# A change to a kernel

A Trainium2 kernel in Tile. Each change is traced through the code before it is run; then its result is given, and at the end why.

## The inputs

From the reference program:

~~~python
D_MODEL = 1024
BATCH = 1
SEQ = 256
DEPTH = 2
D_MLSTM = D_MODEL
N_MLSTM_HEADS = 4
MLSTM_HEAD_DIM = D_MLSTM // N_MLSTM_HEADS
D_CONV = D_MODEL
N_CONV_GROUPS = 8
D_MIX = D_MLSTM + D_CONV
D_IN_PROJ = 2 * D_MLSTM + 2 * D_CONV
MLSTM_CONV_K = 4
CONFORMER_CONV_K = 31
CHUNK = 128
D_FF = 4 * D_MODEL
N_ADA = 6
EPS = 1e-6
DEPTH_2 = 1
MEM_LEN = 256
RMS_EPS = 1e-6
NEG_INF = -1e30
FORCE = 1e6
POOL_WINDOWS = (2, 4, 8, 16)
POOL_GROUPS = len(POOL_WINDOWS)
POOL_GROUP_DIM = D_MODEL // 8
POOL_WIDTH = POOL_GROUPS * POOL_GROUP_DIM
NSA_HEADS = 16
NSA_KV_HEADS = 4
NSA_GROUP = NSA_HEADS // NSA_KV_HEADS
HEAD_DIM = 64
NSA_WIDTH = NSA_HEADS * HEAD_DIM
KV_WIDTH = NSA_KV_HEADS * HEAD_DIM
CMP_LEN = 32
CMP_STRIDE = 16
SEL_BLOCK = 64
N_SELECT = 16
WINDOW = 512
NSA_Q_BLOCK = 64
X_HEADS = 4
X_HEAD_DIM = 128
X_WIDTH = X_HEADS * X_HEAD_DIM
N_BUCKETS = 32
MAX_DISTANCE = 128
PEER_HEADS = 8
N_KEYS = 128
N_EXPERTS = N_KEYS * N_KEYS
PEER_QDIM = 256
PEER_HALF = PEER_QDIM // 2
def setup_inputs(seed=0):
    out = dict(first_inputs(seed))
    for name, value in second_inputs(seed + 1).items():
        if name != "x":
            out[name + "_2"] = value
    return out
def setup_inputs(seed=0):
    import zlib
    import numpy as np
    out = dict(_drawn_inputs(seed))
    spreads = {}
    factors = {'b_conv_m': 5.224,
     'g_mh': 3.716,
     'b_dw': 3.966,
     'g_cn': 2.967,
     'b_cn': 8.0,
     'pe_k_2': 64.0,
     'g_mem_2': 8.0,
     'g_ffn_2': 5.874,
     'rel_bias_2': 3.061,
     'pool_scale_2': 3.895}
    for name, (base, spread) in spreads.items():
        noise = np.random.default_rng([zlib.crc32(name.encode()), seed]).standard_normal(out[name].shape)
        drawn = base * np.exp(spread * noise) if base else spread * noise
        out[name] = __import__('jax').numpy.asarray(drawn.astype(out[name].dtype))
    for name, factor in factors.items():
        out[name] = (out[name] * factor).astype(out[name].dtype)
    return out
~~~

## The kernel

This version passes the check below. Parts that the changes do not touch are left out, as marked.

~~~python
import math
from contextlib import ExitStack
import concourse.bass as bass
import concourse.tile as tile
from concourse import mybir
from concourse._compat import with_exitstack
F32 = mybir.dt.float32
F32R = mybir.dt.float32r
U32 = mybir.dt.uint32
AF = mybir.ActivationFunctionType
OP = mybir.AluOpType
PSUM = bass.MemoryType.PSUM
P = 128
T = 256
D = 1024
KC = 8
L1 = 2
N_B = 101
STORE = 72
EPS = 1e-6
DV = 2
COLS = {}
NCOL = 0
def _cols(*entries):
    global NCOL
    for n, w in entries:
        COLS[n] = (NCOL, w)
        NCOL += w
_cols(("c", 8))
for _l in range(L1):
# ... lines 31 to 35 left out
    if _l == 0:
        EARLY = NCOL
_cols((("w_conv_m", 1), 32), (("w_dv", 1), 31 * DV), (("w_dw", 1), 32 * (8 - DV)), ("g_mix_2", 8),
      ("pool_scale_2", 4), ("g_mem_2", 8), ("g_ffn_2", 8), ("g_final_2", 8))
CONST = {}
NCONST = 0
# ... lines 42 to 44 left out
class Stream:
    RAW, HI, LO = 4, 4, 3
    def __init__(self, nc, pool):
        self.nc, self.pool = nc, pool
        self.units = []
        self.n_dma = self.n_hi = self.n_lo = self.n_use = 0
        self.raw, self.hi, self.lo = {}, {}, {}
        self.sub = nc.vector
    def add(self, ap):
        self.units.append(ap)
    def load(self):
        t = self.pool.tile([P, KC, P], F32, name="wraw", tag="wraw", bufs=self.RAW)
        self.nc.sync.dma_start(t, self.units[self.n_dma])
        self.raw[self.n_dma] = t
        self.n_dma += 1
    def pump(self, ahead=None):
        nc, n = self.nc, len(self.units)
        a_hi, a_lo = (self.HI, self.LO) if ahead is None else (ahead, ahead)
        while True:
            moved = False
            while self.n_dma < n and self.n_dma < self.n_lo + self.RAW:
                self.load()
                moved = True
            i = self.n_hi
            if i < self.n_dma and i < self.n_use + a_hi:
                self.hi[i] = self.pool.tile([P, KC, P], F32R, name="whi", tag="whi", bufs=self.HI)
                nc.scalar.copy(self.hi[i], self.raw[i])
                self.n_hi += 1
                moved = True
            i = self.n_lo
            if i < self.n_hi and i < self.n_use + a_lo:
                self.lo[i] = self.pool.tile([P, KC, P], F32R, name="wlo", tag="wlo", bufs=self.LO)
                self.sub.tensor_tensor(out=self.lo[i], in0=self.raw.pop(i), in1=self.hi[i].bitcast(F32),
                                       op=OP.subtract)
                self.n_lo += 1
                moved = True
            if not moved:
                break
    def next(self):
        self.pump()
        i = self.n_use
        assert i < self.n_lo
        self.n_use += 1
        return self.hi.pop(i), self.lo.pop(i)
@with_exitstack
def build(ctx: ExitStack, tc: tile.TileContext, A, out, stop=None):
    nc = tc.nc
    ctx.enter_context(tc.manual_schedule())
    ADA = 2.8
    ADV = 2.0
    VA = False
    VB = False
    VQ = 0
    BM = 1
    F = (4, 1, 4)
    B = (2, 5, 4, 3, 5, 1)
    V = (4, 1, 3, 4)
    PK = (0,)
    ORD = (1, 0, 2, 3)
    const = ctx.enter_context(tc.tile_pool(name="const", bufs=1))
    wp = ctx.enter_context(tc.tile_pool(name="wp", bufs=1))
    act = ctx.enter_context(tc.tile_pool(name="act", bufs=11))
    sm = ctx.enter_context(tc.tile_pool(name="sm", bufs=2))
    ps = ctx.enter_context(tc.tile_pool(name="ps", bufs=1, space=PSUM))
    dram = ctx.enter_context(tc.tile_pool(name="dram", bufs=1, space=bass.MemoryType.DRAM))
    b1_stack = ExitStack()
    b1 = b1_stack.enter_context(tc.tile_pool(name="b1", bufs=1))
    def big(name, shape=(P, KC, T), dt=F32):
        return act.tile(list(shape), dt, name=name, tag="act")
    def small(name, n=T, bufs=2):
        return sm.tile([P, n], F32, name=name, tag=name, bufs=bufs)
    def mm_bank():
        return ps.tile([P, 512], F32, name="mm", tag="mm", bufs=2)
    def aux_bank():
        return ps.tile([P, 512], F32, name="aux", tag="aux", bufs=2)
    def acc_bank():
        return ps.tile([P, 512], F32, name="acc", tag="acc", bufs=4)
    mm = nc.tensor.matmul
    sc = nc.scalar
    ve = nc.vector
    cols = [const.tile([P, n], F32, name=f"cols{i}") for i, n in enumerate((EARLY, NCOL - EARLY))]
    nc.sync.dma_start(cols[0], A["cols"][:, 0:EARLY])
    def col(name, l=None, i=0, n=1):
        o, w = COLS[(name, l)] if l is not None else COLS[name]
        t, o = (cols[0], o) if o < EARLY else (cols[1], o - EARLY)
        return t[:, o + i:o + i + n]
    x = const.tile([P, KC, T], F32, name="x")
    cst = const.tile([P, NCONST - P], F32, name="cst")
    ident = const.tile([P, P], F32, name="ident")
    nc.sync.dma_start(ident, A["cst"][:, 0:P])
    def load_x():
        nc.sync.dma_start(x, A["xT"])
    def load_consts():
        nc.sync.dma_start(cst, A["cst"][:, P:])
        nc.sync.dma_start(cols[1], A["cols"][:, EARLY:])
    def cc(name, i=0, n=None):
        o, w = CONST[name]
        return cst[:, o - P + i:o - P + i + (n or w)]
    eps = const.tile([P, 1], F32, name="eps")
    nc.gpsimd.memset(eps, EPS)
    ones = {}
    for d in (1, 128, 256):
        ones[d] = const.tile([P, P], F32, name=f"ones{d}")
        nc.gpsimd.memset(ones[d], 1.0 / d)
    table = [None]
    def tab(name):
        if table[0] != name:
            sc.preload_act_table_set(name)
            table[0] = name
    LNEXP, SILU, EXP = "natural_log_exp_and_others", "silu_and_others", "exp_and_others"
    GELU = "gelu_and_others"
    tables = {AF.Ln: (LNEXP,), AF.Exp: (EXP, LNEXP), AF.Tanh: (SILU, EXP, GELU), AF.Silu: (SILU,), AF.Gelu: (GELU,)}
    def actv(o, i, func, **kw):
        if func in tables and table[0] not in tables[func]:
            tab(tables[func][0])
        sc.activation(o, i, func, **kw)
    pending = []
    def flush():
        while pending:
            pending.pop(0)()
    def split_chunk(src, hi, lo):
        sc.copy(hi, src)
        pending.append(lambda: ve.tensor_tensor(out=lo, in0=src, in1=hi.bitcast(F32), op=OP.subtract))
    later = []
    def run_later():
        while later:
            later.pop(0)()
    bgq, fillq = [], []
    credit = [0.0]
    def bg(budget):
        credit[0] += budget
        while bgq and credit[0] > 0:
            try:
                credit[0] -= next(bgq[0]) or 1.0
            except StopIteration:
                bgq.pop(0)
        if not bgq:
            credit[0] = 0.0
    def fill(n):
        while n > 0 and fillq:
            try:
                next(fillq[0])
                n -= 1
            except StopIteration:
                fillq.pop(0)
    def finish(g):
        for _ in g:
            pass
    ws = Stream(nc, wp)
    def three(o, hi, lo, rhs, start, stop):
        xh, xl = rhs
        mm(o, hi, xh, start=start, stop=False)
        mm(o, hi, xl, start=False, stop=False)
        mm(o, lo, xh, start=False, stop=stop)
    def unit(rhs, o, start, stop):
        flush()
        hi, lo = ws.next()
        for k in range(KC):
            three(o, hi[:, k, :], lo[:, k, :], rhs[k], start and k == 0, stop and k == KC - 1)
            if k == 3:
                run_later()
    def unit_pair(rhs, outs):
        flush()
        w = [ws.next() for _ in outs]
        for k in range(KC):
            for o, (hi, lo) in zip(outs, w):
                three(o, hi[:, k, :], lo[:, k, :], rhs[k], k == 0, k == KC - 1)
            if k == 3:
                run_later()
    def pairs(hi, lo):
        return [(hi[:, k, :], lo[:, k, :]) for k in range(KC)]
    def sum_acc(o, sq, k):
        mm(o[:, :T], ones[1], sq, start=k == 0, stop=k == KC - 1)
    def rstd_of(o):
        r = small("rs_r")
        tab(LNEXP)
        actv(r, o[:, :T], AF.Ln, bias=eps, scale=1.0 / D)
        actv(r, r, AF.Exp, scale=-0.5)
        return r
    def sumsq(src):
        o = aux_bank()
        for k in range(KC):
            q = small("sq", bufs=2)
            actv(q, src[:, k, :], AF.Square)
            sum_acc(o, q, k)
        return o
    def modulated(src, o, scale, shift, pump=False):
        r = rstd_of(o)
        fill(F[2])
        hi, lo = big("h_h", dt=F32R), big("h_l", dt=F32R)
        for k in range(KC):
            t = small("ta", bufs=3)
            ve.scalar_tensor_tensor(out=t, in0=src[:, k, :], scalar=scale[:, k:k + 1], in1=r, op0=OP.mult, op1=OP.mult)
            flush()
            if shift is None:
                split_chunk(t, hi[:, k, :], lo[:, k, :])
            else:
                b = shift[:, k:k + 1]
                actv(hi[:, k, :], t, AF.Identity, bias=b)
                pending.append(lambda k=k, t=t, b=b: ve.scalar_tensor_tensor(
                    out=lo[:, k, :], in0=t, scalar=b, in1=hi[:, k, :].bitcast(F32), op0=OP.add, op1=OP.subtract))
            if pump and k < 2:
                ws.pump(k + 1)
            elif k in PK:
                ws.pump()
        return pairs(hi, lo)
    def premod(l, g, isc):
        s = b1.tile([P, KC], F32, name="premod", tag="premod", bufs=2)
        ve.scalar_tensor_tensor(out=s, in0=mods[l][:, isc * 8:isc * 8 + 8], scalar=1.0, in1=col(g, l, n=8),
                                op0=OP.add, op1=OP.mult)
        return s
    def gated(l, g, igt):
        s = b1.tile([P, KC], F32, name="gated", tag="gated", bufs=2)
        ve.tensor_tensor(out=s, in0=mods[l][:, igt * 8:igt * 8 + 8], in1=col(g, l, n=8), op=OP.mult)
        return s
    def sum_squares(o, so, k, st):
        if k == 0:
            st["acc"] = small("sqa", bufs=1)
            tab(LNEXP)
        q = st["acc"] if k == 0 else small("sq", bufs=2)
        actv(q, o, AF.Square)
        if 0 < k < 6:
            nc.gpsimd.tensor_tensor(out=st["acc"], in0=st["acc"], in1=q, op=OP.add)
        if k == 6:
            later.append(lambda: mm(so[:, :T], ones[1], q, start=True, stop=False))
            later.append(lambda: mm(so[:, :T], ones[1], st["acc"], start=False, stop=False))
        if k == 7:
            later.append(lambda: mm(so[:, :T], ones[1], q, start=False, stop=True))
    def evict_y(os, y, k, gcol, so, st):
        for i, o in enumerate(os):
            sum_squares(o, so, k + i, st)
        for i, o in enumerate(os):
            actv(y[:, k + i, :], o, AF.Identity, scale=gcol[:, k + i:k + i + 1])
    def residual(y, so):
        run_later()
        r = rstd_of(so)
        fill(F[0])
        o = aux_bank()
        for k in range(0, KC, 2):
            ts = [small("ta", bufs=3) for _ in range(2)]
            for i, t in enumerate(ts):
                ve.tensor_tensor(out=t, in0=y[:, k + i, :], in1=r, op=OP.mult)
            for i, t in enumerate(ts):
                ve.tensor_tensor(out=x[:, k + i, :], in0=x[:, k + i, :], in1=t, op=OP.add)
                q = small("sq", bufs=2)
                actv(q, x[:, k + i, :], AF.Square)
                sum_acc(o, q, k + i)
            fill(F[1] if k < 6 else 0)
        return o
    tab(SILU)
    csil = const.tile([P, KC], F32, name="csil")
    actv(csil, col("c", n=8), AF.Silu)
    crep = const.tile([P, KC, 32], F32, name="crep")
    ve.tensor_copy(crep, csil[:, :, None].to_broadcast([P, KC, 32]))
    mods = [const.tile([P, 48], F32, name=f"mod{l}") for l in range(L1)]
    def ada(l, part, bank, ahead, eng, vector=False, first=None):
        wt = {}
        def load(n, eng=eng):
            if n < 4:
                wt[n] = big("wada", (P, 2, D))
                eng.dma_start(wt[n], A["w_ada"][l, 2 * n * P:2 * (n + 1) * P, part * D:(part + 1) * D].rearrange(
                    "(a p) d -> p a d", a=2))
        for n in range(ahead):
            load(n, first or eng)
            if ahead == 4:
                yield
        yield ADA
        if vector:
            acc = big("wacc", (P, 2, D))[:, 0, :]
            for n in range(4):
                w = wt.pop(n)
                for a in range(2):
                    c = csil[:, 2 * n + a:2 * n + a + 1]
                    if n + a == 0:
                        ve.tensor_scalar(acc, w[:, a, :], c, None, op0=OP.mult)
                    else:
                        ve.scalar_tensor_tensor(out=acc, in0=w[:, a, :], scalar=c, in1=acc, op0=OP.mult, op1=OP.add)
                    if a:
                        load(n + ahead)
                    yield ADV
        o = bank()
        if vector:
            for g in range(4):
                mm(o[32 * g:32 * g + 32, 0:T], ones[1][:, 0:32], acc[:, g * T:(g + 1) * T], start=True, stop=True,
                   tile_position=(0, 32 * g))
            yield 1.0
        for n in () if vector else range(4):
            w = wt.pop(n)
            for a in range(2):
                for g in range(4):
                    mm(o[32 * g:32 * g + 32, 0:T], crep[:, 2 * n + a, :], w[:, a, g * T:(g + 1) * T],
                       start=n == 0 and a == 0, stop=n == 3 and a == 1, tile_position=(0, 32 * g))
            load(n + ahead)
            yield ADA
        row = b1.tile([P, 512], F32, name="wide", tag="wide", bufs=3)
        sc.copy(row[:, 0:T], o[:, 0:T])
        yield 1.0
        for b in range(2):
            nc.tensor.transpose(o[:, b * P:(b + 1) * P], row[:, b * P:(b + 1) * P], ident)
        m = mods[l][:, part * 8:(part + 1) * 8]
        src = o[:, 0:T].rearrange("p (b g r) -> p g b r", b=2, g=4)[:, :, :, 0]
        ve.tensor_tensor(out=m.rearrange("p (g b) -> p g b", b=2), in0=src,
                         in1=col("b_ada", l, part * 8, 8).rearrange("p (g b) -> p g b", b=2), op=OP.add)
        yield 1.0
    def ada_two(a, b):
        gens = [ada(*n, mm_bank, 4, nc.gpsimd) for n in (a, b)]
        for g in gens:
            for _ in range(5):
                next(g)
        yield
        for n in range(8):
            next(gens[n // 4])
            yield
        for n in range(4):
            next(gens[n % 2], None)
            yield
    rvd = dram.tile([16, 384], F32, name="rvd")
    def bias_rows():
        relx = b1.tile([33, 16], F32, name="relx")
        nc.gpsimd.memset(relx[32:33, :], -1e30)
        nc.sync.dma_start(relx[0:32, :], A["rel"])
        oh = b1.tile([P, 512], F32, name="wide", tag="wide", bufs=3)[0:33, 0:384]
        nc.sync.dma_start(oh, A["buckets"])
        def rest():
            o = mm_bank()
            mm(o[0:16, 0:384], relx, oh, start=True, stop=True)
            rv = b1.tile([P, 512], F32, name="wide", tag="wide", bufs=3)[0:16, 0:384]
            ve.tensor_copy(rv, o[0:16, 0:384])
            nc.gpsimd.dma_start(rvd, rv)
        later.append(rest)
    memo = {}
    def memory_prep():
# ... lines 377 to 390 left out
        for k in range(KC):
            t = small("tb", bufs=3)
            ve.scalar_tensor_tensor(out=t, in0=mt[:, k, :], scalar=col("g_mem_2", i=k), in1=r, op0=OP.mult, op1=OP.mult)
            flush()
            split_chunk(t, hi[:, k, :], lo[:, k, :])
# ... lines 396 to 400 left out
    def memory_keys():
        for c in range(4):
            o = mm_bank()
            hi, lo = ws.next()
            for k in range(KC):
                three(o[:, :T], hi[:, k, :], lo[:, k, :], memo["h"][k], k == 0, k == KC - 1)
                if k % 2:
                    yield
            sc.copy(memo["kv"][:, 0, c, :], o[:, :T])
    def memory_values():
        outs = [mm_bank(), mm_bank()]
        for _ in token_major(memo["h"], outs, 4, 512):
            yield
        for s in range(2):
            sc.copy(memo["kv"][:, 1, 2 * s:2 * s + 2, :].rearrange("p a b -> p (a b)"), outs[s])
    def token_major(rhs, outs, n_units, n):
        per = 1024 // n
        for u in range(n_units):
            hi, lo = ws.next()
            h2 = hi.rearrange("p a b -> p (a b)")
            l2 = lo.rearrange("p a b -> p (a b)")
            for s in range(2):
                for i in range(per):
# ... lines 424 to 426 left out
                    o = outs[s][:, 0:n]
                    mm(o, xh, wh, start=k == 0, stop=False)
                    mm(o, xh, wl, start=False, stop=False)
                    mm(o, xl, wh, start=False, stop=k == KC - 1)
                    if n == 512 or i % 2:
                        yield
    if stop is None or stop < 2:
        for l in range(L1 if stop is None else stop + 1):
            for u in range(54):
                ws.add(A["wA"][l, u])
            if l == 1 and stop is None:
                for u in range(4):
                    ws.add(A["wB"][u])
            for u in range(54, 118):
                ws.add(A["wA"][l, u])
    if stop is None or stop >= 2:
        for u in range(4 if stop is None else 0, N_B):
            ws.add(A["wB"][u])
        for j in range(STORE):
            ws.add(A["pu"][j])
        for j in range(P):
            if j + STORE < P:
                ws.add(A["pu"][j + STORE])
            ws.add(A["pv"][:, j, :].rearrange("i (c d) -> i c d", c=KC))
    apad = [b1.tile([P, 288], F32, name=f"apad{i}") for i in range(DV + 2)]
    xpad = [b1.tile([P, 3 + T], F32, name=f"xpad{i}") for i in range(3)]
    for t in apad + xpad:
        nc.gpsimd.memset(t, 0.0)
    cvd = [dram.tile([D, 288], F32, name=f"cvd{l}") for l in range(L1)]
    def layer(l, xo):
        h = modulated(x, xo, premod(l, "g_pre_mix", 1), mods[l][:, 0:8], l == 0)
        tab(SILU)
        wg = b1.tile([P, 24, 32], F32, name="wg", tag="wg", bufs=1)
        (nc.gpsimd if l else nc.sync).dma_start(wg, A["wg"][l])
        if l == 0:
            bgq.extend(ada(0, n, acc_bank, 2, nc.gpsimd, VA, sc if n == 2 else None) for n in (2, 3))
        win = {}
        order, normed = ORD, []
        load = [c for c2 in order for c in (2 * c2, 2 * c2 + 1) if c >= DV]
        cv = big("cv")
        wdv = b1.tile([P, DV, 31], F32, name="wdv", tag="wdv", bufs=1)
        ve.tensor_scalar(wdv.rearrange("p a b -> p (a b)"), col("w_dv", l, n=31 * DV), 0.5, None, op0=OP.mult)
        def conv_vector():
            for cs in [range(c, min(c + 2, DV)) for c in range(0, DV, 2)]:
                for c in cs:
                    actv(cv[:, c, :], apad[c][:, 0:T], AF.Identity, scale=wdv[:, c, 0:1], bias=col("b_dw", l, c))
                for k in range(1, 31):
                    for c in cs:
                        ve.scalar_tensor_tensor(out=cv[:, c, :], in0=apad[c][:, k:k + T], scalar=wdv[:, c, k:k + 1],
                                                in1=cv[:, c, :], op0=OP.mult, op1=OP.add)
                        yield
        cvg = conv_vector()
        def dv(n):
            for _ in range(n):
                if next(cvg, True):
                    break
        def conv_load():
            if not load:
                return
            c = load.pop(0)
            r = b1.tile([P, 4, 284], F32, name="cwin", tag="cwin", bufs=2)
            src = cvd[l][:, :]
            for j in range(4):
                nc.sync.dma_start(r[32 * j:32 * j + 32],
                                    bass.AP(tensor=src.tensor, offset=src.offset + c * P * 288 + j,
                                            ap=[[288, 32], [32 * 288, 4], [1, 284]]))
            t = b1.tile([P, 32, 32], F32, name="ctap", tag="ctap", bufs=2)
            nc.gpsimd.tensor_tensor(out=t, in0=col("w_dw", l, (c - DV) * 32, 32)[:, :, None].to_broadcast([P, 32, 32]),
                                    in1=cc("diag")[:, None, :].to_broadcast([P, 32, 32]), op=OP.mult)
            win[c] = (r, t)
        def conv31(c):
            o = aux_bank()
            r, t = win.pop(c)
            for k in range(8):
                for g in range(4):
                    mm(o[32 * g:32 * g + 32, 0:T], t[:, g * 8 + k, :], r[:, g, 4 * k:4 * k + T], start=k == 0,
                       stop=k == 7, tile_position=(0, 32 * g))
                if k % 2:
                    yield
            conv_load()
            actv(cv[:, c, :], o[:, 0:T], AF.Identity, bias=col("b_dw", l, c), scale=0.5)
        def conv_norm(c2):
            mu = aux_bank()
# ... lines 510 to 512 left out
            sq = b1.tile([P, 512], F32, name="wide", tag="wide", bufs=3)
# ... lines 514 to 516 left out
            s2 = b1.tile([P, 512], F32, name="wide", tag="wide", bufs=3)
            tab(LNEXP)
            actv(s2, mu, AF.Ln, bias=eps)
            actv(s2, s2, AF.Exp, scale=-0.5)
            ve.tensor_tensor(out=cp2, in0=cp2, in1=s2, op=OP.mult)
            normed.append(c2)
            yield
        for c in range(KC):
            bank = mm_bank if c else aux_bank
            ob, oa = bank(), bank()
            if c == 0:
# ... lines 528 to 547 left out
        def taps(c):
            t = small("ta", bufs=3)
            xm = xms.pop(c)
            actv(t, xm[:, 0:T], AF.Identity, scale=col("w_conv_m", l, c * 4), bias=col("b_conv_m", l, c))
            for k in range(1, 4):
                ve.scalar_tensor_tensor(out=t, in0=xm[:, k:k + T], scalar=col("w_conv_m", l, c * 4 + k), in1=t,
                                        op0=OP.mult, op1=OP.add)
            return t
        def conv4(c, t):
            xc = small("tb", bufs=3)
            actv(xc, t, AF.Silu)
            split_chunk(xc, xch[:, c, :], xcl[:, c, :])
        sz = big("sz")
        hg = b1.tile([P, KC], F32, name="hg", tag="hg", bufs=2)
# ... lines 562 to 597 left out
        vsum = b1.tile([P, 2, 4], F32, name="vsum", tag="vsum", bufs=1)
# ... lines 599 to 618 left out
        def transpose_v(c2):
            o = aux_bank()
            for j in range(2):
                c = 2 * c2 + j
                for s in range(2):
                    nc.tensor.transpose(o[:, j * T + s * P:j * T + (s + 1) * P],
                                        v[:, s, c // 2, (c % 2) * P:(c % 2 + 1) * P], ident)
            ve.tensor_copy(vT[:, 2 * c2:2 * c2 + 2, :].rearrange("p a b -> p (a b)"), o)
# ... lines 627 to 661 left out
        actv(ft, ft, AF.Exp, scale=-1.0)
# ... lines 663 to 666 left out
        def scores(hd):
            so = acc_bank()
            ss.append(so)
            for k in range(2):
                kc = hd * 2 + k
                mm(so[:, 0:T], kk[:, kc, 0:P], q[:, kc, :], start=k == 0, stop=k == 1)
            for k in range(2):
                kc = hd * 2 + k
                mm(so[:, T:384], kk[:, kc, P:], q[:, kc, P:], start=k == 0, stop=k == 1)
        for hd in range(4):
            scores(hd)
        ve.tensor_tensor(out=ft, in0=fg, in1=ft, op=OP.subtract)
        one_row = ones[1][:, 0:1].to_broadcast([P, T])
        ve.tensor_tensor_scan(bcum, one_row, ft, 0.0, op0=OP.mult, op1=OP.add)
        ve.tensor_tensor(out=rr, in0=ig, in1=bcum, op=OP.subtract)
# ... lines 682 to 685 left out
        ve.tensor_tensor_scan(mx, one_row, rr, 0.0, op0=OP.mult, op1=OP.max)
        negm = b1.tile([P, 512], F32, name="wide", tag="wide", bufs=3)[:, 0:384]
        ve.tensor_scalar(negm[:, 0:T], mx, -1.0, None, op0=OP.mult)
        ve.tensor_scalar(negm[:, T:], mx[:, P:], -1.0, None, op0=OP.mult)
        rc = b1.tile([P, 2, 4], F32, name="rc", tag="rc", bufs=1)
        ve.tensor_copy(rc, rT[:, 0:T].rearrange("p (s h r) -> p s h r", s=2, h=4)[:, :, :, 0])
        ve.tensor_tensor(out=emt, in0=bcum, in1=mx, op=OP.add)
        nv = b1.tile([P, 2, 4], F32, name="nv", tag="nv", bufs=1)
# ... lines 694 to 696 left out
        def weights(hd):
            wb = mm_bank()
            mm(wb[:, 0:384], cc("sel_b", hd * P, P), negm, start=True, stop=True)
            w = b1.tile([P, 384], F32, name="mw", tag="mw", bufs=2)
            tab(LNEXP)
            actv(w[:, 0:T], wb[:, 0:T], AF.Exp, bias=rc[:, 0, hd:hd + 1])
            actv(w[:, T:], wb[:, T:384], AF.Exp, bias=rc[:, 1, hd:hd + 1])
            for o in (0, T):
                nc.gpsimd.affine_select(w[:, o:o + P], w[:, o:o + P], pattern=[[1, P]], compare_op=OP.is_ge,
                                        fill=0.0, base=0, channel_multiplier=-1)
            wts.append(w)
        weights(0)
        actv(emt, emt, AF.Exp, scale=-1.0)
        den = mm_bank()
        nsb = big("nsb")
        for hd in range(4):
            for s in range(2):
                ve.tensor_scalar(v[:, s, hd, :], v[:, s, hd, :], nv[:, s, hd:hd + 1], None, op0=OP.add)
            sw = b1.tile([P, 384], F32, name="msw", tag="msw", bufs=2)
# ... lines 716 to 721 left out
            for e in range(2):
                mm(no[:, e * T:(e + 1) * T], v[:, 0, hd, e * P:(e + 1) * P], sw[:, 0:T], start=True, stop=False)
                mm(no[:, e * T + P:(e + 1) * T], v[:, 1, hd, e * P:(e + 1) * P], sw[:, T:], start=False, stop=True)
            mm(den[32 * hd:32 * hd + 32, 0:T], ones[1][:, 0:32], sw[:, 0:T], start=True, stop=False,
               tile_position=(0, 32 * hd))
            mm(den[32 * hd:32 * hd + 32, P:T], ones[1][:, 0:32], sw[:, T:], start=False, stop=True,
               tile_position=(0, 32 * hd))
            sq = b1.tile([P, 512], F32, name="wide", tag="wide", bufs=3)
# ... lines 730 to 737 left out
        ve.tensor_tensor(out=dd, in0=dd, in1=emt, op=OP.max)
        ve.scalar_tensor_tensor(out=dd, in0=dd, scalar=EPS, in1=dd, op0=OP.mult, op1=OP.mult)
        ve.tensor_tensor(out=vv, in0=den[:, T:], in1=dd, op=OP.add)
        ve.tensor_scalar(vv, vv, 1e18, None, op0=OP.min)
        tab(LNEXP)
        actv(vv, vv, AF.Ln)
        actv(vv, vv, AF.Exp, scale=-0.5)
        bg(B[4])
        hmh, hml = big("hm_h", dt=F32R), big("hm_l", dt=F32R)
# ... lines 747 to 759 left out
        tab(SILU)
        if l == 1 and stop is None:
            bgq.append(memory_prep())
        for m in range(KC):
            bg(1)
            while m // 2 not in normed:
                bg(1)
            unit(hm, yo[m], m % 2 == 0, False)
            actv(cv[:, m, :], cv[:, m, :], AF.Silu, bias=col("b_cn", l, m), scale=col("g_cn", l, m))
            split_chunk(cv[:, m, :], ah[:, m, :], al[:, m, :])
            bg(1)
        if l == 0:
            fillq.append(ada_two((0, 5), (1, 1)))
            fill(1)
        elif stop is None:
            fillq.append(memory_keys())
        gc = gated(l, "g_post_mix", 2)
        y = big("y")
        so = aux_bank()
        st = {}
        for m in range(KC):
            unit(pairs(ah, al), yo[m], False, m % 2 == 1)
            bg(1)
            if m % 2:
                evict_y((yo[m - 1], yo[m]), y, m - 1, gc, so, st)
        bg(1000)
        xo = residual(y, so)
        h = modulated(x, xo, premod(l, "g_pre_mlp", 4), mods[l][:, 24:32])
        fill(1000)
        accs = [acc_bank() for _ in range(4)]
        yo = [accs[m // 2][:, (m % 2) * T:(m % 2 + 1) * T] for m in range(KC)]
        so = None
        if l == 0 and stop is None:
            bgq.extend(ada(1, n, aux_bank, 2, nc.gpsimd, True) for n in (0, 4))
        elif l == 1:
            bgq.append(ada(1, 5, aux_bank, 2, nc.gpsimd, True))
        def square(c, o, fh, fl):
            r = small("ta", bufs=3)
            actv(r, o, AF.Relu)
            f = small("tb", bufs=3)
            actv(f, r, AF.Square)
            split_chunk(f, fh[:, c, :], fl[:, c, :])
        for kg in range(4):
            fh, fl = big("f_h", dt=F32R), big("f_l", dt=F32R)
            for c in range(KC):
                if kg == 0 and c < 2:
                    if c == 0:
                        o2 = [aux_bank()[:, :T] for _ in range(2)]
# ... lines 808 to 814 left out
            if kg == 3:
# ... lines 816 to 820 left out
                if l == 0:
                    fillq.append(ada_two((1, 2), (1, 3)))
                    fill(1)
                elif stop is None:
                    fillq.append(memory_values())
            for m in range(KC):
                unit(pairs(fh, fl), yo[m], kg == 0 and m % 2 == 0, kg == 3 and m % 2 == 1)
                bg(1)
                if kg == 3 and m % 2:
                    evict_y((yo[m - 1], yo[m]), y, m - 1, gc, so, st)
        return residual(y, so)
    if stop is None or stop < 2:
        parts = [ada(0, n, mm_bank, 4, nc.sync) for n in (1, 0)]
        for n in range(10):
            next(parts[n // 5])
            if n == 4:
                load_x()
            if n == 7:
                ws.load()
                ws.load()
        load_consts()
        bias_rows()
        ws.pump(0)
        xo = sumsq(x)
        for g in parts:
            finish(g)
        for l in range(L1):
            xo = layer(l, xo)
            fill(1000)
            if stop == l:
                break
    else:
        load_x()
        load_consts()
        bias_rows()
        xo = sumsq(x)
    b1_stack.close()
    if stop is not None and stop < 2:
        nc.sync.dma_start(out, x)
        return
    if stop is not None:
        finish(memory_prep())
        flush()
        finish(memory_keys())
        finish(memory_values())
    wk_stack = ctx.enter_context(ExitStack())
    wk = wk_stack.enter_context(tc.tile_pool(name="wk", bufs=1))
    wcmp = big("wcmp", (P, 2, 16, 64))
    nc.sync.dma_start(wcmp, A["wcmp"])
    pe = wk.tile([P, 2, 16], F32, name="pe")
    nc.sync.dma_start(pe, A["pe"])
    wgrp = wk.tile([P, 4, P], F32, name="wgrp")
    nc.sync.dma_start(wgrp, A["wgrp"])
    src = rvd[:, :]
    tzs = []
    for g2 in range(2):
        tz = big("tz", (P, KC, T))
        nc.sync.dma_start(tz, bass.AP(tensor=src.tensor, offset=src.offset + g2 * 8 * 384,
                                      ap=[[1, P], [384, 8], [1, T]]))
        tzs.append(tz)
    kcz = wk.tile([P, 4, 32], F32, name="kcz")
    nc.gpsimd.memset(kcz, 0.0)
    vcx = wk.tile([P, 2, 4, 32], F32, name="vcx")
    nc.gpsimd.memset(vcx, 0.0)
    vcr = wk.tile([P, 4, 4, 64], F32, name="vcr")
    nc.gpsimd.memset(vcr, 0.0)
    tcm = wk.tile([P, 2, 16, 32], F32, name="tcm")
    nc.gpsimd.memset(tcm, -1e30)
    up, *pa = [wk.tile([P, 16 + T], F32, name=f"up{i}") for i in range(3)]
    for t in (up, *pa):
        nc.gpsimd.memset(t[:, 0:16], 0.0)
    mkv = memo["kv"]
    h = modulated(x, xo, col("g_mix_2", n=8), None)
    tab(EXP)
    kz = big("kz", (P, 4, 512))
    nc.gpsimd.memset(kz, 0.0)
    def tokens(i, outs):
        tok = wk.tile([P, 4, T], F32, name="tok", tag="st", bufs=2)
        for c in range(2):
            for hf in range(2):
                r = slice(64 * hf, 64 * hf + 64)
                sc.copy(tok[0:64, 2 * c + hf, :], outs[c][r, :T])
                sc.copy(tok[64:128, 2 * c + hf, 0:T - 1], outs[c][r, 1:T])
        blk = wk.tile([P, 16, 4, 15], F32, name="blk", tag="pt", bufs=2)
        for l2 in range(0, 16, 8):
# ... lines 906 to 909 left out
    def compress(i, blk):
# ... lines 911 to 915 left out
        for gp in range(2):
            if i == 0:
                for hf in range(2):
                    r = slice(64 * hf, 64 * hf + 64)
                    ve.tensor_copy(kcz[r, 2 * gp + hf, 0:15], o[r, gp * 15:gp * 15 + 15])
            else:
                ve.tensor_copy(vcx[:, gp, :, 0:15], o[:, None, gp * 15:gp * 15 + 15].to_broadcast([P, 4, 15]))
    def spread_vc():
        tr = aux_bank()
        for gp in range(2):
            nc.tensor.transpose(tr[:, gp * P:(gp + 1) * P], vcx[:, gp].rearrange("p a b -> p (a b)"), ident)
        for r in range(4):
            b = slice(32 * r, 32 * r + 32)
            ve.tensor_copy(vcr[b, r].rearrange("p a b -> p (a b)"), tr[b, 0:T])
# ... lines 930 to 937 left out
    bgs = wk.tile([P, 2, 3, 16], F32, name="bgs")
    o = mm_bank()
    unit(h, o[:, :T], True, True)
    bgT = small("ta", bufs=3)
    actv(bgT, o[:, :T], AF.Tanh, scale=0.5)
    def spread_gates():
        tr = aux_bank()
        for t in range(2):
            nc.tensor.transpose(tr[:, t * P:(t + 1) * P], bgT[:, t * P:(t + 1) * P], ident)
        ve.tensor_scalar(bgs.rearrange("p t b h -> p t (b h)"),
                         tr[:, 0:T].rearrange("p (t n) -> p t n", t=2)[:, :, 0:48], 1.0, 0.5, op0=OP.add,
                         op1=OP.mult)
        ve.tensor_scalar(bgs[:, 0, 0, :], bgs[:, 0, 0, :], cc("has"), None, op0=OP.mult)
    later.append(spread_gates)
    q = big("q")
    for c in range(KC):
        o = mm_bank()
        unit(h, o[:, :T], True, True)
        actv(q[:, c, :], o[:, :T], AF.Copy, scale=0.125)
        if c == 0:
            later.append(lambda: compress(1, blk_v))
# ... lines 959 to 964 left out
    pct = wk.tile([P, 4, T], F32, name="pct")
    def cmp_steps(g):
# ... lines 967 to 977 left out
        p = wk.tile([P, 2, 4, 32], F32, name="pc", tag="pc", bufs=2)
        p3 = p.rearrange("p t r c -> p (t r) c")
        ve.tensor_tensor(out=p.rearrange("p t r c -> p t (r c)"), in0=tr[:, 0:T].rearrange("p (t n) -> p t n", t=2),
                         in1=tcm[:, :, 4 * g:4 * g + 4, :].rearrange("p t r c -> p t (r c)"), op=OP.add)
        m = wk.tile([P, 2, 4], F32, name="cm", tag="cm", bufs=2)
        m2 = m.rearrange("p t r -> p (t r)")
        ve.tensor_reduce(m2, p3, axis=mybir.AxisListType.X, op=OP.max)
        ve.tensor_tensor(out=p3, in0=p3, in1=m2[:, :, None].to_broadcast([P, 8, 32]), op=OP.subtract)
# ... lines 986 to 989 left out
        ve.tensor_tensor(out=m, in0=m, in1=bgs[:, :, 0, 4 * g:4 * g + 4], op=OP.mult)
        ve.tensor_tensor(out=p3, in0=p3, in1=m2[:, :, None].to_broadcast([P, 8, 32]), op=OP.mult)
# ... lines 992 to 997 left out
    def cmp_all():
        gens = [cmp_steps(g) for g in range(4)]
        for n in range(7):
            for g in range(3, -1, -1):
                if 0 <= n - g < 4:
                    next(gens[g])
            yield
# ... lines 1005 to 1020 left out
    def cross():
# ... lines 1022 to 1024 left out
        def c1(t, h2):
            if h2 == 0:
                ps_[t] = (wk.tile([P, 4, T], F32, name="xp", tag="st", bufs=2),
                          wk.tile([P, 4], F32, name="xm4", tag="xm4", bufs=2),
                          wk.tile([P, 4], F32, name="xf4", tag="xf4", bufs=2))
# ... lines 1030 to 1040 left out
        def c2(t):
            p, m, f = ps_[t]
            ve.reciprocal(f, f)
            for hd in range(4):
                ve.tensor_scalar(p[:, hd, :], p[:, hd, :], f[:, hd:hd + 1], None, op0=OP.mult)
        def c3(t, h2):
            p = ps_[t][0]
            tr = aux_bank()
            for j in range(2):
                for mb in range(2):
                    nc.tensor.transpose(tr[:, (j * 2 + mb) * P:(j * 2 + mb + 1) * P],
                                        p[:, 2 * h2 + j, mb * P:(mb + 1) * P], ident)
            sc.copy(pt[:, 2 * h2:2 * h2 + 2, :, t * P:(t + 1) * P].rearrange("p a b t -> p (a b) t"),
                    tr.rearrange("p (a t) -> p a t", a=4))
        def c4(hd):
            o = aux_bank()
            for mb in range(2):
                vv = mkv[:, 1].rearrange("p a b -> p (a b)")[:, mb * 512 + hd * P:mb * 512 + (hd + 1) * P]
                mm(o[:, 0:T], vv, pt[:, hd, mb, :], start=mb == 0, stop=mb == 1)
            split_chunk(o[:, 0:T], xo2[0][:, 0, hd, :], xo2[0][:, 1, hd, :])
# ... lines 1061 to 1081 left out
    vt = wk.tile([P, 2, 2, T], F32, name="vt")
# ... lines 1083 to 1092 left out
    def att_scores(u):
# ... lines 1094 to 1096 left out
        st = wk.tile([P, 2, 2, ns], F32, name="st", tag="st", bufs=2)
# ... lines 1098 to 1106 left out
        m = wk.tile([P, 2, 2], F32, name="sm4", tag="sm4", bufs=3)
        m4 = m.rearrange("p i b -> p (i b)")
        ve.tensor_reduce(m4, s4, axis=mybir.AxisListType.X, op=OP.max, negate=True)
        f = wk.tile([P, 2, 2], F32, name="sf4", tag="sf4", bufs=3)
# ... lines 1111 to 1114 left out
    def att_scale(u, st, f):
        g, tch, rp = u
        s4 = st.rearrange("p i b s -> p (i b) s")
        f4 = f.rearrange("p i b -> p (i b)")
        ve.reciprocal(f4, f4)
        hd = g * 4 + rp * 2
        ve.tensor_tensor(out=f, in0=f, in1=bgs[:, tch, 1:3, hd:hd + 2].rearrange("p b h -> p h b"), op=OP.mult)
        for n in range(4):
            ve.tensor_scalar(s4[:, n, :], s4[:, n, :], f4[:, n:n + 1], None, op0=OP.mult)
    def att_transpose(u, st):
        g, tch, rp = u
        nb = 2 if tch else 1
        pt = wk.tile([P, 2 * nb, 2, P], F32, name="pt", tag="pt", bufs=2)
# ... lines 1128 to 1173 left out
    def pool_mix(g, pl):
        o = mm_bank()
        mm(o[:, :T], wgrp[:, g, :], pl, start=True, stop=True)
        t = small("tb", bufs=3)
        actv(t, o[:, :T], AF.Copy, scale=col("pool_scale_2", i=g))
        split_chunk(t, plh[:, g, :], pll[:, g, :])
    for g in range(4):
# ... lines 1181 to 1190 left out
        ve.scalar_tensor_tensor(out=pl, in0=a[:, 16:], scalar=1.0 / w, in1=up[:, 16:], op0=OP.mult,
                                op1=OP.subtract)
        ve.tensor_tensor(out=pl[:, 0:16], in0=a[:, 16:32], in1=cc("rcnt", g * 16, 16), op=OP.mult)
        ve.tensor_tensor(out=pl[:, 0:16], in0=pl[:, 0:16], in1=up[:, 16:32], op=OP.subtract)
        later.append(lambda g=g, pl=pl: pool_mix(g, pl))
        bg(1)
    bgq.append(attention())
    bg(1)
    mg = big("mg")
    def merge(br, c, y):
        o = mm_bank()
        unit(h, o[:, :T], True, True)
        sg = small("sg")
        actv(sg, o[:, :T], AF.Tanh, scale=0.5)
        bg(BM)
        o = mm_bank()
        flush()
        y(o[:, :T], c)
        if br == 0:
            ve.scalar_tensor_tensor(out=mg[:, c, :], in0=sg, scalar=1.0, in1=o[:, :T], op0=OP.add, op1=OP.mult)
        else:
            t = small("ta", bufs=3)
            ve.scalar_tensor_tensor(out=t, in0=sg, scalar=1.0, in1=o[:, :T], op0=OP.add, op1=OP.mult)
            ve.tensor_tensor(out=mg[:, c, :], in0=mg[:, c, :], in1=t, op=OP.add)
    half = {}
    def y_half(rh, rl, key):
        def f(o, c):
            if c % 2 == 0:
                half[key] = ws.next()
            hi, lo = half[key]
            for k in range(4):
                n = (c % 2) * 4 + k
                three(o, hi[:, n, :], lo[:, n, :], (rh[:, k, :], rl[:, k, :]), k == 0, k == 3)
        return f
# ... lines 1225 to 1231 left out
    on = pairs(*onhl)
    mgh, mgl = big("mg_h", dt=F32R), big("mg_l", dt=F32R)
    for c in range(KC):
        merge(1, c, lambda o, c: unit(on, o, True, True))
        split_chunk(mg[:, c, :], mgh[:, c, :], mgl[:, c, :])
    xo = aux_bank()
    def project(c, o):
        ve.scalar_tensor_tensor(out=x[:, c, :], in0=o[:, :T], scalar=0.5, in1=x[:, c, :], op0=OP.mult, op1=OP.add)
        sum_squares(x[:, c, :], xo, c, sst)
    sst = {}
    mgp = pairs(mgh, mgl)
    outs = [mm_bank(), mm_bank()]
    unit_pair(mgp, [o[:, :T] for o in outs])
    for c in range(KC):
        if c < 2:
            o = outs[c]
        else:
            o = mm_bank()
            unit(mgp, o[:, :T], True, True)
        project(c, o)
    run_later()
    if stop == 2:
        nc.sync.dma_start(out, x)
        return
    wk_stack.close()
    pp = ctx.enter_context(tc.tile_pool(name="pp", bufs=1))
    h = modulated(x, xo, col("g_ffn_2", n=8), None)
    sk = big("sk", (P, 16, P))
    nc.sync.dma_start(sk, A["sk"])
    iota = pp.tile([P, P], F32, name="iota")
    nc.gpsimd.iota(iota, pattern=[[1, P]], base=0, channel_multiplier=0, allow_small_or_imprecise_dtypes=True)
    sv = pp.tile([P, 2, 16, 16], F32, name="sv")
    iu = pp.tile([P, 2, 16, 16], U32, name="iu")
    icol, jcol, gcol = [pp.tile([P, T], F32, name=n) for n in ("icol", "jcol", "gcol")]
    def top16(src, val, idx):
        w = pp.tile([P, T], F32, name="tk", tag="tk", bufs=2)[:, 0:src.shape[-1]]
        ve.max(val[:, 0:8], src)
        ve.max_index(idx[:, 0:8], val[:, 0:8], src)
        ve.match_replace(w, val[:, 0:8], src, -3e38)
        ve.max(val[:, 8:16], w)
        ve.max_index(idx[:, 8:16], val[:, 8:16], w)
    def keys(grp, t, bank):
        for i in range(4):
            hp = grp * 4 + i
            top16(bank[:, i * P:(i + 1) * P], sv[:, t, hp, :], iu[:, t, hp, :])
            yield 1.7
    def route(t):
        X = mybir.AxisListType.X
        fi = pp.tile([P, 16, 16], F32, name="fi", tag="fi", bufs=1)
        ve.tensor_copy(fi, iu[:, t])
        cand = pp.tile([P, 8, 16, 16], F32, name="cand", tag="st8", bufs=2)
        s2 = sv[:, t].rearrange("p (h s) k -> p h s k", s=2)
        f2 = fi.rearrange("p (h s) k -> p h s k", s=2)
        ve.tensor_tensor(out=cand, in0=s2[:, :, 0, :, None].to_broadcast([P, 8, 16, 16]),
                         in1=s2[:, :, 1, None, :].to_broadcast([P, 8, 16, 16]), op=OP.add)
        best = pp.tile([P, 8, 16], F32, name="best", tag="best", bufs=1)
        pos = pp.tile([P, 2, 8, 16], U32, name="pos", tag="pos", bufs=1)
# ... lines 1289 to 1294 left out
        pf = pp.tile([P, 2, 8, 16], F32, name="pf", tag="pf", bufs=1)
        ve.tensor_copy(pf, pos)
        top = pp.tile([P, 8], F32, name="top", tag="top", bufs=1)
        ve.tensor_copy(top, best[:, :, 0])
        ve.tensor_tensor(out=best, in0=best, in1=top[:, :, None].to_broadcast([P, 8, 16]), op=OP.subtract)
        actv(best, best, AF.Exp)
        sm8 = pp.tile([P, 8], F32, name="sm8", tag="sm8", bufs=1)
        ve.tensor_reduce(sm8, best, axis=X, op=OP.add)
        ve.reciprocal(sm8, sm8)
        ve.tensor_tensor(out=best, in0=best, in1=sm8[:, :, None].to_broadcast([P, 8, 16]), op=OP.mult)
        yield 2.0
        dst = [best.rearrange("p h k -> p (h k)")]
        for s in range(2):
            eq = pp.tile([P, 8, 16, 16], F32, name="eq", tag="st8", bufs=2)
# ... lines 1309 to 1324 left out
    NB = 4
    KBUD, UBUD, WCOST = 2.6, 2.6, 1.2
    wd = dram.tile([16, P, P * 16], F32, name="wd")
    def onehots(b):
        oa = pp.tile([P, NB, P], F32, name="oa", tag="oa", bufs=2)
        ob = pp.tile([P, NB, P], F32, name="ob", tag="ob", bufs=2)
        for i in range(NB):
            t = b * NB + i
            ve.tensor_scalar(oa[:, i, :], iota, icol[:, t:t + 1], None, op0=OP.is_equal)
            ve.tensor_scalar(ob[:, i, :], iota, jcol[:, t:t + 1], gcol[:, t:t + 1], op0=OP.is_equal, op1=OP.mult)
        return oa, ob
    wts = {}
    def load_w(jb):
        w = pp.tile([P, 16, 8, 16], F32, name="wt", tag="st8", bufs=2)
        nc.sync.dma_start(w.rearrange("p g j t -> p g (j t)"),
                          wd[:, :, jb * 128:(jb + 1) * 128].rearrange("g p n -> p g n"))
        wts[jb] = w
    def weights():
        nxt = onehots(0)
        stg = None
        for b in range(T // NB):
# ... lines 1346 to 1351 left out
            if b % 4 == 0:
                stg = pp.tile([P, P, 16], F32, name="stg", tag="st8", bufs=2)
# ... lines 1354 to 1358 left out
    ws.sub = nc.gpsimd
    gens = []
    for grp in range(4):
        while any(g.gi_frame is not None for g in gens[:max(0, 2 * grp - 2)]):
# ... lines 1363 to 1370 left out
            def score(i=i, hp=hp, qc=qc, banks=banks):
                for t in range(2):
                    mm(banks[t][:, i * P:(i + 1) * P], qc[:, t * P:(t + 1) * P], sk[:, hp, :], start=True, stop=True)
            later.append(score)
            bg(KBUD)
        def select(grp=grp, banks=banks):
            for t in range(2):
                g = keys(grp, t, banks[t])
                gens.append(g)
                bgq.append(g)
# ... lines 1381 to 1383 left out
    def slot(j):
        j %= STORE
        return store[j // 8][:, j % 8, :]
    def u_unit(j):
        o = mm_bank()
        unit(h, o[:, :T], True, True)
        return o
# ... lines 1391 to 1395 left out
    ws.sub = nc.vector
    def weighted(j):
        if j % 8 == 0 and j // 8 + 1 < 16:
            load_w(j // 8 + 1)
        w = wts[j // 8][:, :, j % 8, :]
        g = small("ta", bufs=3)
        ve.tensor_tensor(out=g.rearrange("p (a b) -> p a b", a=16), in0=slot(j).rearrange("p (a b) -> p a b", a=16),
                         in1=w, op=OP.mult)
        return g
    def split(g):
        gh = pp.tile([P, T], F32R, name="gh", tag="gh", bufs=2)
        gl = pp.tile([P, T], F32R, name="gl", tag="gl", bufs=2)
        split_chunk(g, gh, gl)
        flush()
        return gh, gl
# ... lines 1411 to 1426 left out
    xo = aux_bank()
# ... lines 1428 to 1439 left out
        ve.scalar_tensor_tensor(out=x[:, c, :], in0=x[:, c, :], scalar=col("g_final_2", i=c), in1=r, op0=OP.mult,
                                op1=OP.mult)
        if c % 2:
            nc.sync.dma_start(out[:, c - 1:c + 1, :], x[:, c - 1:c + 1, :])
def layout(inp):
    import numpy as np
    f = {k: np.asarray(v) for k, v in inp.items()}
    def colmat(v, w):
        return v.reshape(w, P).T
    def actT(v):
        return v.reshape(T, KC, P).transpose(2, 1, 0)
    cols = np.zeros((P, NCOL), np.float32)
    def put(name, l, a):
        o, w = COLS[(name, l)] if l is not None else COLS[name]
        cols[:, o:o + w] = a
# ... lines 1455 to 1471 left out
    def putc(name, a):
        o, w = CONST[name]
        cst[:, o:o + w] = a
# ... lines 1475 to 1481 left out
    def tiles(w):
        K, M = w.shape
        return w.reshape(K // P, P, M // P, P).transpose(2, 1, 0, 3)
# ... lines 1485 to 1510 left out
    def kvc(i):
        return w2[:, o_kv + 256 * i:o_kv + 256 * (i + 1)]
    def rows(w, n):
        return w.reshape(w.shape[0] * n // 1024 // P, 1024 // n, P, n).transpose(0, 2, 1, 3).reshape(-1, P, KC, P)
    def halves(w):
        t = tiles(w)
        return t.reshape(4, 2, P, 4, P).transpose(0, 2, 1, 3, 4).reshape(4, P, KC, P)
# ... lines 1518 to 1553 left out
def kernel(**inputs):
# ... lines 1555 to 1559 left out
    aps = {n: nc.dram_tensor(n, a.shape, mybir.dt.from_np(a.dtype), kind="ExternalInput").ap()
           for n, a in arrays.items()}
    out = nc.dram_tensor("out", (P, KC, T), F32, kind="ExternalOutput").ap()
# ... lines 1563 to 1567 left out
~~~

## The check

Each version is built for the chip and then run in the instruction-level simulator with its race detector on. The run must end, and the outputs must be finite and agree with the reference within bounds. A version can fail by a data race, a semaphore race, a deadlock, NaN or inf, wrong values, a read of memory that it has not written, or a refusal by the build. The simulator fills memory that was never written with NaN and refuses most reads of bytes that still belong to an earlier tile. Tile gives a tile its slot at its first write; tiles of one tag take their slots in the order in which the code first writes them, while other ready work may be reordered; a deadlock over slots is found when the kernel is built.

## Change 1, to the kernel above

~~~diff
--- before.py
+++ after.py
@@ -228,14 +228,22 @@
             actv(q, src[:, k, :], AF.Square)
             sum_acc(o, q, k)
         return o
-    def modulated(src, o, scale, shift, pump=False):
-        r = rstd_of(o)
-        fill(F[2])
+    def modulated(src, r, scale, shift, between=None):
         hi, lo = big("h_h", dt=F32R), big("h_l", dt=F32R)
-        for k in range(KC):
-            t = small("ta", bufs=3)
-            ve.scalar_tensor_tensor(out=t, in0=src[:, k, :], scalar=scale[:, k:k + 1], in1=r, op0=OP.mult, op1=OP.mult)
+        ts = []
+        for k in range(KC + 1):
+            if k < KC:
+                t = small("ta", bufs=3)
+                ve.scalar_tensor_tensor(out=t, in0=src[:, k, :], scalar=scale[:, k:k + 1], in1=r, op0=OP.mult,
+                                        op1=OP.mult)
+                ts.append(t)
             flush()
+            if k == 0 and between:
+                between()
+            if k == 0 and between or k == KC and not between:
+                continue
+            k -= 1 if between else 0
+            t = ts[k]
             if shift is None:
                 split_chunk(t, hi[:, k, :], lo[:, k, :])
             else:
@@ -243,9 +251,7 @@
                 actv(hi[:, k, :], t, AF.Identity, bias=b)
                 pending.append(lambda k=k, t=t, b=b: ve.scalar_tensor_tensor(
                     out=lo[:, k, :], in0=t, scalar=b, in1=hi[:, k, :].bitcast(F32), op0=OP.add, op1=OP.subtract))
-            if pump and k < 2:
-                ws.pump(k + 1)
-            elif k in PK:
+            if k in PK:
                 ws.pump()
         return pairs(hi, lo)
     def premod(l, g, isc):
@@ -453,13 +459,14 @@
     for t in apad + xpad:
         nc.gpsimd.memset(t, 0.0)
     cvd = [dram.tile([D, 288], F32, name=f"cvd{l}") for l in range(L1)]
-    def layer(l, xo):
-        h = modulated(x, xo, premod(l, "g_pre_mix", 1), mods[l][:, 0:8], l == 0)
+    def layer(l, r, between):
+        h = modulated(x, r, premod(l, "g_pre_mix", 1), mods[l][:, 0:8], between)
         tab(SILU)
         wg = b1.tile([P, 24, 32], F32, name="wg", tag="wg", bufs=1)
         (nc.gpsimd if l else nc.sync).dma_start(wg, A["wg"][l])
         if l == 0:
             bgq.extend(ada(0, n, acc_bank, 2, nc.gpsimd, VA, sc if n == 2 else None) for n in (2, 3))
+            next(bgq[0])
         win = {}
         order, normed = ORD, []
         load = [c for c2 in order for c in (2 * c2, 2 * c2 + 1) if c >= DV]
@@ -784,7 +791,9 @@
                 evict_y((yo[m - 1], yo[m]), y, m - 1, gc, so, st)
         bg(1000)
         xo = residual(y, so)
-        h = modulated(x, xo, premod(l, "g_pre_mlp", 4), mods[l][:, 24:32])
+        r = rstd_of(xo)
+        fill(F[2])
+        h = modulated(x, r, premod(l, "g_pre_mlp", 4), mods[l][:, 24:32])
         fill(1000)
         accs = [acc_bank() for _ in range(4)]
         yo = [accs[m // 2][:, (m % 2) * T:(m % 2 + 1) * T] for m in range(KC)]
@@ -842,10 +851,14 @@
         bias_rows()
         ws.pump(0)
         xo = sumsq(x)
-        for g in parts:
-            finish(g)
+        finish(parts[0])
+        r = rstd_of(xo)
+        def between():
+            ws.pump(2)
+            finish(parts[1])
         for l in range(L1):
-            xo = layer(l, xo)
+            xo = layer(l, r, None if l else between)
+            r = rstd_of(xo)
             fill(1000)
             if stop == l:
                 break
@@ -853,7 +866,7 @@
         load_x()
         load_consts()
         bias_rows()
-        xo = sumsq(x)
+        r = rstd_of(sumsq(x))
     b1_stack.close()
     if stop is not None and stop < 2:
         nc.sync.dma_start(out, x)
@@ -890,7 +903,7 @@
     for t in (up, *pa):
         nc.gpsimd.memset(t[:, 0:16], 0.0)
     mkv = memo["kv"]
-    h = modulated(x, xo, col("g_mix_2", n=8), None)
+    h = modulated(x, r, col("g_mix_2", n=8), None)
     tab(EXP)
     kz = big("kz", (P, 4, 512))
     nc.gpsimd.memset(kz, 0.0)
@@ -1255,7 +1268,7 @@
         return
     wk_stack.close()
     pp = ctx.enter_context(tc.tile_pool(name="pp", bufs=1))
-    h = modulated(x, xo, col("g_ffn_2", n=8), None)
+    h = modulated(x, rstd_of(xo), col("g_ffn_2", n=8), None)
     sk = big("sk", (P, 16, P))
     nc.sync.dma_start(sk, A["sk"])
     iota = pp.tile([P, P], F32, name="iota")
~~~

### Trace

1. The diff, hunk by hunk.
 - `modulated`: takes `r` instead of the PSUM bank. The loop runs `KC + 1` trips, and with `between` the split lags the multiply by one trip. Tags "ta" (3), "act" (11). `fill(F[2])` and the `pump` flag go.
 - `modulated` tail: only `if k in PK: ws.pump()` remains.
 - `layer`: takes `r, between`, and adds `next(bgq[0])` for l == 0.
 - Before the MLP: `rstd_of(xo)` and `fill(F[2])` are now in the caller.
 - Start-up: `finish(parts[0])`, `rstd_of`, then `between()` pumps two units and finishes `parts[1]`. `rstd_of` follows each layer.
 - `stop` path, `g_mix_2` and `g_ffn_2` calls: pass `r`.

2. Loop with `between`. Trip 0: t0 is written, `flush()` runs, `between()` runs, `continue`. Trip 1: t1 is written, flush is empty, k becomes 0, `t = ts[0]`; `hi[:, 0]` is written from t0 and lo0 is appended. Trip 2: t2, flush emits lo0, then hi1. Trip 7: t7, flush emits lo5, hi6. Trip 8: no multiply, flush emits lo6, k becomes 7, hi7, and lo7 stays pending. Reassigning `k` does not disturb the `for`. All eight chunks are covered once.

3. Without `between`: trip k writes tk, flushes lo(k-1), writes hi k. Trip 8 flushes lo7 and continues. Chunks 0 to 7 are covered, and lo7 comes merely earlier than the next `unit`'s flush.

4. Can three "ta" slots hold the lagged loop? t3 takes t0's slot at trip 3. t0's readers are hi0 (trip 1) and lo0, emitted by the flush in trip 2, before t3. At trip 4, t4 needs t1, read by hi1 in trip 2 and lo1 in trip 3. At trip 7, t7 needs t4, whose lo4 came at trip 6. Every release precedes the reusing write on the same Vector queue, and `between` allocates no "ta". No slot cycle.

5. Who writes the operands before the first read? `parts` is `ada(0, n, ...)` for n in (1, 0). `parts[0]` writes `mods[0][:, 8:16]`, which `premod(l, "g_pre_mix", 1)` reads while arguments are evaluated, after `finish(parts[0])`. The shift `mods[0][:, 0:8]` comes from `parts[1]`, finished inside `between()` at trip 0. Its first read is `bias=b` at trip 1. The slice taken earlier is only a view, so the write is traced before the read and Tile orders them. The index `shift[:, k:k + 1]` uses the decremented k, as do hi and lo; `scale` uses the undecremented k along with `src`. Each pair matches.

6. `ada` progress. With `ahead` 4 there are four load yields and one `yield ADA`; the ten `next` calls leave both generators at the point before `o = bank()`. `finish(parts[0])` takes one "mm" bank, `finish(parts[1])` the other. `rest` from `bias_rows` takes a third much later in `run_later`, reusing the first after the Vector add read it. "wide" first writes go oh, row, row, rv; rv takes the slot of the first row, whose readers, the transposes in `finish(parts[0])`, come long before rv. Good.

7. Can the "act" pool block? Eight wada tiles, then h_h and h_l make ten of 11 even if nothing were released. In fact hi is first written at trip 1 and lo at trip 2, after the code of `parts[1]`, and the wada readers are matmuls that depend on DMAs and `crep` only.

8. Engine cycle around `between`. Vector: t0 (needs r from Scalar), lo of unit 0, lo of unit 1, mods add, t1. Scalar: Ln, Exp for r, unit copies, row copy, hi0. TensorE: matmuls of part 0 row, transposes. The row copy waits on matmuls, transposes on the row copy, the add on transposes, hi0 on the add. Every edge points forward in trace order, so no loop.

9. Weight stream. After `ws.pump(0)` raws 0 to 3 are loaded. `pump(2)` copies hi0, lo0, hi1, lo1 and loads raws 4 and 5; the load of 4 comes after `raw.pop(0)` is used by lo0. At decremented k = 0, `ws.pump()` goes on to hi0..3 (4 slots) and lo0..2 (3 slots), loading up to raw 6. Live raws 3 to 6 fill four slots. `next` later finds i < n_lo. The weight loads on the Sync queue wait on Scalar copies and Vector subtracts traced earlier.

10. `next(bgq[0])`. Item 0 is `ada(0, 2, acc_bank, 2, ..., first=sc)`: two `load` calls on the Scalar queue, then `yield ADA`. Two act slots are taken, with h_h and h_l live, so four. The first `bg` call is among left-out lines; until then the two tiles are live earlier than formerly. Does anything need those slots in between? The printed allocations there are few (`cv` among them), and after the first `bg` the same set was live anyway. The consumed yield cost is not charged to `credit`, so the queue only runs sooner; `bg(1000)` drains it before the MLP regardless. The bank request `acc_bank()` comes one step earlier, and the mix phase's later acc requests follow it in program order. Nothing printed makes this a cycle.

11. `rs_r` has two slots. In a layer: residual r, then the MLP r, then the final residual r (reusing the first), then the next layer's r, reusing the MLP r after its eight multiplies. The latter keeps its slot until its last read, in `modulated` of layer 1, and no printed `rstd_of` call comes between: `fill(1000)` runs `ada_two` or `memory_values`, neither of which calls it. On the way to `g_mix_2`, closing b1 does not free `r`, which lives in `sm`. `memory_prep` is partly left out; in the full run it sits in bgq of layer 1, after that r has been used.

12. `rstd_of` moved ahead of `fill(1000)`. It reads the aux bank just accumulated by `sum_acc` through k = 7 with stop. Reading it earlier frees the bank earlier. The table name is tracked at trace time, and later functions outside the set reload it. `premod` for layer 1 still runs after `fill(1000)`; parts 0 and 1 of `mods[1]` come from the same queues as formerly, and their draining is unaltered.

13. Names. Inside `layer`, parameter `r` is rebound before the MLP; nested helpers printed bind their own `r`. At build level `r` is not rebound between the loop and `modulated(x, r, col("g_mix_2"...))` in the printed lines. `rstd_of(xo)` for `g_ffn_2` reads the bank filled by `project` and `run_later()`.

14. Weighing. The riskiest new access is the bias read of `mods[0][:, 0:8]`, closed by `between()` finishing `parts[1]` at trip 0 while the first split comes at trip 1. The remaining doubt is the early act slots against left-out lines. The forecast is a pass.

Verdict before the run: it passes the check (chance of passing: 88 in 100).

### Result

The version passed the check.

## Why change 1 passed

A near version deadlocked:

~~~text
DeadlockException: Deadlock detected!
Tile ta_284 (needed by I-285, InstTensorScalarPtr from kernel.py::237) is waiting for a slot of tag 'ta' (without tag= or offset=, a tile's tag is its name) of pool 'sm' (bufs=3); all of that tag's slots are held by ta_219, ta_221, ta_273.
Tile wraw_325 (needed by I-326, InstDMACopy from kernel.py::57) is waiting for a slot of tag 'wraw' (without tag= or offset=, a tile's tag is its name) of pool 'wp' (bufs=4); all of that tag's slots are held by wraw_146, wraw_227, wraw_233, wraw_280.
If the tiles on a line above must be live at the same time, raise bufs= for their tag or give some of them another tag.
[cut]
~~~

From that version to this one:

~~~diff
--- before.py
+++ after.py
@@ -232,5 +232,5 @@
         hi, lo = big("h_h", dt=F32R), big("h_l", dt=F32R)
         ts = []
-        for k in range(KC + 2):
+        for k in range(KC + 1):
             if k < KC:
                 t = small("ta", bufs=3)
@@ -239,9 +239,9 @@
                 ts.append(t)
             flush()
-            if k == 1 and between:
+            if k == 0 and between:
                 between()
-            if k < 2 and between or k >= KC and not between:
+            if k == 0 and between or k == KC and not between:
                 continue
-            k -= 2 if between else 0
+            k -= 1 if between else 0
             t = ts[k]
             if shift is None:
~~~

The tightest place is the three "ta" slots. The multiply writing `t` stands before `flush()` in each trip, so a trip's new tile needs its slot's old reader flushed in an earlier trip. With `k -= 1 if between else 0`, t0 feeds hi0 in trip 1, lo0 is appended there, and trip 2's `flush()` emits it. t3 takes t0's slot in trip 3, one trip later. The same spacing holds through t7, which needs t4, whose lo4 is flushed in trip 6.

The near version had `k -= 2` and `k < 2 and between`. There t0 is first split in trip 2, so lo0 is only in `pending` when trip 3 writes t3. lo0 would be emitted by the `flush()` after that write, on the same Vector queue: t3 waits for a reader that stands behind it. The message fits. ta_284 is likely t3, and ta_219, ta_221 and ta_273 likely t0, t1 and t2, with the id gap being `between()`, which there ran after t1. The `wraw_325` wait is likely a consequence.

The rule is `bufs=3` plus slot reuse only after the old tile's last reader, with each engine's order fixed as written by `tc.manual_schedule()`: it comes from the code and the message.

On a chip. No chip run of this version is shown, and a pass in the simulator leaves that open.

The trace in hindsight. Step 4 decided it: it ran the lagged loop against three "ta" slots and found lo0 emitted in trip 2, before t3, the exact margin that the near version loses. Its recounted cases hold: lo1 in trip 3 before t4, lo4 in trip 6 before t7. Step 14 named the bias read of `mods[0][:, 0:8]` as riskiest, though the near run shows the slot margin was the tight one. Step 9's stream counts recount correctly: raws 3 to 6 fill four slots. Steps 10 and 11 rested partly on left-out lines (the first `bg` call, `memory_prep`); the pass settles the doubt over early act slots. The `stop` paths are not run.

To carry over. When a loop is software-pipelined with a deferred reader such as `pending` and `tc.manual_schedule()` fixes each engine's order, find the trip in which the last reader of each tile is emitted, and check that, where it is on the same engine as the write that takes its slot, it precedes that write, counting the `flush()` position inside the trip.
